# A change to a kernel

A Trainium2 kernel in Tile. Each change is traced through the code before it is run; then its result is given, and at the end why.

## The inputs

From the reference program:

~~~python
D_MODEL = 1024
BATCH = 1
SEQ = 256
DEPTH = 1
GRID_W = 64
CTX_LEN = 256
HEAD_DIM = 64
A_HEADS = 8
A_KV_HEADS = 2
A_GROUP = A_HEADS // A_KV_HEADS
A_WIDTH = A_HEADS * HEAD_DIM
B_HEADS = 4
B_V_DIM = 2 * HEAD_DIM
B_WIDTH = B_HEADS * B_V_DIM
N_BRANCH = 2
A_Q_COLS = A_HEADS * HEAD_DIM
A_KV_COLS = A_KV_HEADS * HEAD_DIM
B_QK_COLS = B_HEADS * 2 * HEAD_DIM
IN_SPLIT = [A_Q_COLS, A_KV_COLS, A_KV_COLS, B_QK_COLS, B_QK_COLS, B_WIDTH, D_MODEL, D_MODEL]
IN_COLS = sum(IN_SPLIT)
IN_OFFSETS = [int(v) for v in np.cumsum(IN_SPLIT)[:-1]]
ROPE_THETA = 10000.0
AXIS_PAIRS = HEAD_DIM // 4
Q_BLOCK = 128
N_EXPERTS = 32
TOP_K = 4
D_EXPERT = D_MODEL
SWIGLU_LIMIT = 7.0
SWIGLU_ALPHA = 1.702
MOE_BLOCK = 128
N_MOD = 6
EPS = 1e-6
SUBLN_EPS = 1e-5
N_HEADS_SB = 8
N_HEADS_FOX = 8
N_HEADS_MOBA = 8
BRANCH_WIDTH = 8 * HEAD_DIM
N_BRANCH_2 = 3
D_FF = 4 * D_MODEL
MOBA_BLOCK = 256
MOBA_TOPK = 3
MOBA_Q_CHUNK = 32
RMS_EPS = 1e-6
NEG_INF = -1e30
FORGET_BIAS_INIT = 2.0
def setup_inputs(seed=0):
    out = dict(first_inputs(seed))
    for name, value in second_inputs(seed + 1).items():
        if name != "x":
            out[name + "_2"] = value
    return out
def setup_inputs(seed=0):
    import zlib
    import numpy as np
    out = dict(_drawn_inputs(seed))
    spreads = {}
    factors = {'norm_attn': 4.557,
     'q_norm_a': 8.0,
     'k_norm_a': 8.0,
     'q_norm_b': 6.902,
     'k_norm_b': 7.443,
     'lambda_q1': 4.374,
     'lambda_q2': 181.104,
     'lambda_k2': 4.676,
     'subln_b': 3.871,
     'router_b': 3.994,
     'b_gate': 8.0,
     'b_up': 8.0,
     'b_down': 8.0,
     'norm_mix_2': 4.473,
     'norm_mlp_2': 9.299,
     'norm_final_2': 19.997}
    for name, (base, spread) in spreads.items():
        noise = np.random.default_rng([zlib.crc32(name.encode()), seed]).standard_normal(out[name].shape)
        drawn = base * np.exp(spread * noise) if base else spread * noise
        out[name] = __import__('jax').numpy.asarray(drawn.astype(out[name].dtype))
    for name, factor in factors.items():
        out[name] = (out[name] * factor).astype(out[name].dtype)
    return out
~~~

## The kernel

This version passes the check below. Parts that the changes do not touch are left out, as marked.

~~~python
from contextlib import ExitStack
import numpy as np
import concourse.bass as bass
import concourse.tile as tile
from concourse import mybir
F32 = mybir.dt.float32
F32R = mybir.dt.float32r
BF = mybir.dt.bfloat16
I32 = mybir.dt.int32
U32 = mybir.dt.uint32
AF = mybir.ActivationFunctionType
OP = mybir.AluOpType
AX = mybir.AxisListType
PSUM = bass.MemoryType.PSUM
D = 1024
T = 256
NE = 32
CAP = 64
NPAIR = NE // 2
# ... lines 20 to 40 left out
    after = (p[:, None] > p[None, :]).astype(np.float32)
# ... lines 42 to 64 left out
def build(tc, I, out, dbg=None, stop=None):
# ... lines 66 to 68 left out
    def pool(name, bufs=1, st=None, **kw):
# ... lines 70 to 77 left out
    def at(name):
# ... lines 79 to 82 left out
    whp = pool("whp", bufs=3)
# ... lines 84 to 87 left out
    sl = {k: I[k][0] for k in (
        "x", "ctx", "w_ada", "w_in", "w_oa", "w_ob", "w_out", "router_w", "w_gate", "w_up", "w_down",
        "b_gate", "b_up", "b_down", "w_in_2", "w_branch_2", "w_out_2", "w_up_2", "w_down_2")}
# ... lines 91 to 107 left out
    ada_src = [sl["w_ada"][:, 2048 * g:2048 * g + 2048].rearrange("(k p) n -> p k n", p=128) for g in range(3)]
# ... lines 109 to 114 left out
    def add_oab(key, c0):
        oa, ob = sl["w_oa"], sl["w_ob"]
# ... lines 117 to 124 left out
    def add_first(s):
        for kk in range(4):
            src = sl["w_ada"][256 * kk:256 * kk + 256, 0:2048].rearrange("(k p) (f h n) -> p k f h n", p=128, f=2, h=2)
# ... lines 128 to 133 left out
    qa_src = feat(sl["w_in"], 0, 512)
    add(("qa", 0), qa_src[:, 0:4])
    add(("kva", 0), feat(sl["w_in"], 512, 256))
    add_first(1)
    add(("qa", 1), qa_src[:, 4:8])
    add_cols("kb", sl["w_in"], 1280, (1, 1))
    add_cols("qb", sl["w_in"], 768, (1, 1))
    add_cols("vb", sl["w_in"], 1792, (1, 1))
    for c in range(4):
        add_cols(("g1", c), sl["w_in"], 2304 + 512 * c, ((1, 1), (2, 2), (2, 1), (1, 0))[c])
# ... lines 144 to 146 left out
    add_cols(("wo", 0), sl["w_out"], 0)
    add_cols(("wo", 1), sl["w_out"], 512)
    def add_exp(nm, p, h):
        for jh in range(2):
            for ab in range(2):
                add((nm, p, h, jh, ab), feat(sl["w_" + nm][2 * p + ab], 512 * h, 512)[:, 4 * jh:4 * jh + 4])
    for p in range(NPAIR + 1):
        if p < NPAIR:
# ... lines 155 to 159 left out
        if p < NPAIR:
            add_exp("gate", p, 1)
            add_exp("up", p, 1)
    for n, c0 in (("a", 0), ("b", 1536), ("c", 3080)):
        add_cols(("k2", n), sl["w_in_2"], c0 + 512)
        add_cols(("q2", n), sl["w_in_2"], c0)
        add_cols(("v2", n), sl["w_in_2"], c0 + 1024)
    for n in range(3):
        for h in range(2):
            add_cols(("g2", n, h), sl["w_in_2"], 4616 + 1024 * n + 512 * h)
        add_rows(("br", n), sl["w_branch_2"][n], 0)
    add_cols(("wo2", 0), sl["w_out_2"], 0)
    add_cols(("wo2", 1), sl["w_out_2"], 512)
    for c in range(9):
        if c < 8:
            add_cols(("fu", c), sl["w_up_2"], 512 * c)
        if c > 0:
            add_rows(("fd", c - 1), sl["w_down_2"], 512 * (c - 1))
    nxt = [0]
    live = {}
# ... lines 180 to 235 left out
            wl = whp.tile([128, 1024], F32, name="wl", tag="wl")
# ... lines 237 to 321 left out
    x_sb = keep.tile([128, 2, D], F32, name="x_sb")
# ... lines 323 to 326 left out
    gm_b = keep.tile([128, D], F32, name="gm_b")
# ... lines 328 to 332 left out
    b3 = {nm: keep.tile([96, D], BF, name=nm + "3") for nm in ("b_gate", "b_up")}
# ... lines 334 to 340 left out
    def part_rstd(parts, out=None):
        ss = small.tile([128, 2], F32, name="ss", tag="ss")
        V.tensor_tensor(ss, parts[:, :, 0], parts[:, :, 1], op=OP.add)
        return rsqrt(ss, 2, 1.0 / D, 1e-6, out)
# ... lines 345 to 356 left out
    def row_rstd(src):
# ... lines 358 to 361 left out
        return rsqrt(ss, 2, 1.0 / D, 1e-6)
# ... lines 363 to 386 left out
    def body():
# ... lines 388 to 397 left out
        nc.sync.dma_start(out=x_sb, in_=sl["x"].rearrange("(t p) d -> p t d", p=128))
# ... lines 399 to 406 left out
        nc.sync.dma_start(out=xc, in_=sl["ctx"].rearrange("(t p) d -> p t d", p=128))
# ... lines 408 to 507 left out
        ga_b = p1.tile([128, D], F32, name="ga_b")
# ... lines 509 to 678 left out
        def attend_b():
# ... lines 680 to 694 left out
            def trans(u):
# ... lines 696 to 700 left out
                at_ = pp.tile([128, 4, 128], F32, name="at", tag="pt")
# ... lines 702 to 791 left out
        at("proj")
# ... lines 793 to 809 left out
        nc.scalar.dma_start(out=rw, in_=sl["router_w"].rearrange("(j p) n -> p j n", p=128))
        nc.scalar.dma_start(out=rbr, in_=I["router_b"])
        for nm in ("b_gate", "b_up"):
            o = b3[nm]
            t = big("bt")
            u = t[:, 1024:].bitcast(BF)[:96, :D]
            t = t[:96, :D]
            for k in range(3):
                nc.sync.dma_start(out=t[32 * k:32 * k + 32], in_=sl[nm])
# ... lines 819 to 836 left out
        at("attn")
# ... lines 838 to 842 left out
        for h in range(2):
# ... lines 844 to 861 left out
            for b in range(2):
                j = 4 * h + 2 * b
                m1 = pp.tile([128, 2, T], F32, name="m1", tag="pexp")
                m2 = pp.tile([128, 2, T], F32, name="m2", tag="pexp1")
                V.scalar_tensor_tensor(out=m1, in0=tg[0][:, j:j + 2], scalar=1.0, in1=pso[b], op0=OP.add, op1=OP.mult)
                V.scalar_tensor_tensor(out=m2, in0=tg[1][:, j:j + 2], scalar=1.0, in1=psq[b], op0=OP.add, op1=OP.mult)
                V.tensor_tensor(m1, m1, m2, op=OP.add)
# ... lines 869 to 909 left out
        at("x1")
# ... lines 911 to 914 left out
        at("x2")
        block2()
    def moe(pl, parts):
        ph = phase()
        m1 = pool("m1", st=ph)
        m2 = pool("m2", bufs=2, st=ph)
# ... lines 921 to 933 left out
        eq = m2.tile([128, 2, 4, 32], F32, name="teq", tag="sc")
# ... lines 935 to 945 left out
        with nc.allow_low_precision(reason="at most one of the four is 1, the others are 0"):
# ... lines 947 to 952 left out
        V.scalar_tensor_tensor(out=pos, in0=pp_, scalar=1.0, in1=sel_b, op0=OP.add, op1=OP.mult)
        V.tensor_scalar(out=pos, in0=pos, scalar1=-1.0, scalar2=None, op0=OP.add)
        def token_weights():
            V.tensor_reduce(out=sm[:, :, 0], in_=pr, axis=AX.X, op=OP.add)
            V.reciprocal(sm[:, :, 1], sm[:, :, 0])
            V.tensor_tensor(pr, pr, sm[:, :, 1:2].to_broadcast([128, 2, 4]), op=OP.mult)
            V.tensor_tensor(eq, eq, pr.unsqueeze(3).to_broadcast([128, 2, 4, 32]), op=OP.mult)
            V.tensor_reduce(out=wt, in_=eq.rearrange("p t k e -> p t e k"), axis=AX.X, op=OP.add)
            dump("wt", wt)
            t = m1.tile([128, 2, 32], F32, name="w3t")
            V.tensor_copy(w3[:, :, 0], wt)
            V.tensor_tensor(t, wt, w3[:, :, 0], op=OP.subtract)
            V.tensor_copy(w3[:, :, 1], t)
            V.tensor_tensor(t, t, w3[:, :, 1], op=OP.subtract)
            V.tensor_copy(w3[:, :, 2], t)
        pairs = {}
        def prep1(p):
            gr = m2.tile([128, 2, 2, CAP], F32, name="gr", tag="gr")
            for tt in range(2):
                for e in range(2):
                    V.tensor_scalar(out=gr[:, tt, e], in0=iota, scalar1=pos[:, tt, 2 * p + e:2 * p + e + 1],
                                    scalar2=rr[:, tt:tt + 1], op0=OP.is_equal, op1=OP.mult)
            gb = m2.tile([128, 2, 2, CAP], BF, name="gb", tag="gb")
            V.tensor_tensor(gb, iota.unsqueeze(1).unsqueeze(1).to_broadcast([128, 2, 2, CAP]),
                            pos[:, :, 2 * p:2 * p + 2].unsqueeze(3).to_broadcast([128, 2, 2, CAP]), op=OP.is_equal)
            pairs[p] = dict(gr=gr, gb=gb)
        def prep2(p):
            d = pairs[p]
            xg = m2.tile([128, 8, 2 * CAP], F32, name="xg", tag="xg")
            n = 2 if p == 0 else 4
            for g in range(8 // n):
                ps = bank("a", shape=(128, n, 2 * CAP))
                for k in range(n):
                    j = n * g + k
                    for tt in range(2):
                        PE.matmul(ps[:, k], x_sb[:, tt, 128 * j:128 * j + 128],
                                  d["gr"][:, tt].rearrange("p e s -> p (e s)"), start=tt == 0, stop=tt == 1)
                for k in range(n):
                    j = n * g + k
                    if g % 2:
                        V.tensor_scalar(out=xg[:, j], in0=ps[:, k], scalar1=abm[:, 0, j:j + 1],
                                        scalar2=abm[:, 1, j:j + 1], op0=OP.mult, op1=OP.add)
                    else:
                        S.activation(xg[:, j], ps[:, k], AF.Identity, bias=abm[:, 1, j:j + 1],
                                     scale=abm[:, 0, j:j + 1])
            d["xg"] = xg
        def prep3(p):
            d = pairs[p]
            gb = d["gb"].rearrange("p t e s -> p t (e s)")
            ps = bank("a", dt=BF, shape=(128, T))
            for tt in range(2):
                PE.transpose(ps[:, 128 * tt:128 * tt + 128], gb[:, tt], identb)
            sc = m2.tile([128, T], F32, name="sc", tag="sc")
            V.tensor_copy(r32(sc), ps)
            pw = bank("a", shape=(128, 3, 32))
            for tt in range(2):
                PE.matmul(pw.rearrange("p a e -> p (a e)"), gb[:, tt], w3[:, tt].rearrange("p a e -> p (a e)"),
                          start=tt == 0, stop=tt == 1)
            ws = m2.tile([128, 1], F32, name="ws", tag="ws")
            for ab in range(2):
                V.tensor_reduce(out=ws[64 * ab:64 * ab + 64], in_=pw[64 * ab:64 * ab + 64, :, 2 * p + ab],
                                axis=AX.X, op=OP.add)
            d["sc"] = sc
            d["ws"] = ws
        ov = m1.tile([128, 96], F32, name="ov")
        oidx = m1.tile([128, 96], F32, name="oidx")
        nov = m1.tile([128, 1], I32, name="nov")
        def count_blocks():
            pc = bank("a", shape=(128, 32))
            for tt in range(2):
                PE.matmul(pc, ones_b, sel_b[:, tt], start=tt == 0, stop=tt == 1)
            V.tensor_tensor(ov.rearrange("p (k e) -> p k e", k=3), pc.unsqueeze(1).to_broadcast([128, 3, 32]),
                            ebase.rearrange("p (k e) -> p k e", k=3), op=OP.is_gt)
            V.tensor_tensor_scan(out=oidx, data0=ones[:, 0:96], data1=ov, initial=0.0, op0=OP.mult, op1=OP.add)
            V.tensor_copy(nov, oidx[:, 95:96])
            V.tensor_tensor(oidx, oidx, ov, op=OP.subtract)
        prep1(0)
        count_blocks()
        prep2(0)
        w3 = m1.tile([128, 2, 3, 32], BF, name="w3")
# ... lines 1033 to 1046 stand in the diff
                    PE.matmul(acc[tt][h], wtt[:, 128 * tt:128 * tt + 128], bd[:, 512 * h:512 * h + 512],
                              start=False, stop=False)
        for tt in range(2):
            for h in range(2):
                PE.matmul(acc[tt][h], kh[0:32, 384:512], kh[0:32], start=True, stop=False)
        tc.keep_in_program_order(S.preload_act_table_set("sigmoid_and_others"))
        state = {}
        def expert_mm(nm, p, h, lhs, bias):
            ps = bank("a")
            if bias is not None:
                PE.matmul(ps, sel3[:, 2 * p:2 * p + 2].rearrange("p e s -> p (e s)"),
                          b3[bias][:, 512 * h:512 * h + 512], start=True, stop=False)
            for jh in range(2):
                w = [live[(nm, p, h, jh, ab)].rearrange("p (j n) -> p j n", j=4) for ab in range(2)]
                for jj in range(4):
                    j = 4 * jh + jj
                    for ab in range(2):
                        PE.matmul(ps[64 * ab:64 * ab + 64], lhs(j, ab), w[ab][:, jj],
                                  start=bias is None and j == 0, stop=j == 7)
                for ab in range(2):
                    free((nm, p, h, jh, ab))
            return ps
        def xg_of(p):
            xg = pairs[p]["xg"]
            return lambda j, ab: xg[:, j, 64 * ab:64 * ab + 64]
        def gate(p, h):
            ps = expert_mm("gate", p, h, xg_of(p), "b_gate")
            gs = whp.tile([128, 1024], F32, name="gs", tag="wh")
            g_, s_ = gs[:, 0:512], gs[:, 512:1024]
            V.tensor_scalar(out=g_, in0=ps, scalar1=7.0, scalar2=None, op0=OP.min)
            S.activation(s_, g_, AF.Sigmoid, scale=1.702)
            V.tensor_tensor(g_, g_, s_, op=OP.mult)
            state["g", p, h] = g_
        def up(p, h):
            ps = expert_mm("up", p, h, xg_of(p), "b_up")
            u_ = m2.tile([128, 512], F32, name="e2", tag="e2")
            V.tensor_scalar(out=u_, in0=ps, scalar1=7.0, scalar2=-7.0, op0=OP.min, op1=OP.max)
            V.scalar_tensor_tensor(out=u_, in0=u_, scalar=1.0, in1=state.pop(("g", p, h)), op0=OP.add, op1=OP.mult)
            state["a", p, h] = u_
        def trans(p, h):
            a = state.pop(("a", p, h))
            if h == 0:
                state["at", p] = m2.tile([128, 8, 128], F32, name="at", tag="at")
            ps = bank("a", shape=(128, 4, 128))
            for i in range(4):
                PE.transpose(ps[:, i], a[:, 128 * i:128 * i + 128], ident)
            S.copy(state["at", p][:, 4 * h:4 * h + 4], ps)
        def down(p, h):
            at_ = state["at", p]
            ps = expert_mm("down", p, h, lambda j, ab: at_[:, j, 64 * ab:64 * ab + 64], None)
            ws = pairs[p]["ws"]
            y = whp.tile([128, 1024], F32, name="y", tag="wl")
            yh, yl = y[:, 0:512], y[:, 512:1024]
            split_out(yh, yl, ps, ws)
            state["y", p, h] = (yh, yl)
        def scatter(p):
            sc = pairs[p]["sc"]
            for h in range(2):
                yh, yl = state.pop(("y", p, h))
                for tt in range(2):
                    st_ = r32(sc[:, 128 * tt:128 * tt + 128])
                    PE.matmul(acc[tt][h], st_, r32(yh), start=False, stop=False)
                    PE.matmul(acc[tt][h], st_, r32(yl), start=False, stop=p == NPAIR - 1)
        it = m1.tile([128, 1], F32, name="it")
        G.memset(it, 0.0)
        def overflow():
            nv = nc.values_load(nov[0:1, 0:1], min_val=0, max_val=16)
            with tc.For_i(0, nv, 1):
                oh = m1.tile([128, 96], F32, name="oh")
                eb = m1.tile([128, 8], F32, name="eb")
                V.scalar_tensor_tensor(out=oh, in0=oidx, scalar=it, in1=ov, op0=OP.is_equal, op1=OP.mult)
                jk = m1.tile([128, 96], F32, name="jk")
                V.scalar_tensor_tensor(out=jk, in0=oh, scalar=1.0, in1=eid, op0=OP.mult, op1=OP.mult,
                                       accum_out=eb[:, 0:1])
                V.scalar_tensor_tensor(out=jk, in0=oh, scalar=1.0, in1=ebase, op0=OP.mult, op1=OP.mult,
                                       accum_out=eb[:, 1:2])
                V.tensor_scalar(out=it, in0=it, scalar1=1.0, scalar2=None, op0=OP.add)
                ei = m1.tile([1, 1], I32, name="ei")
                V.tensor_copy(ei, eb[0:1, 0:1])
                ev = nc.sync.value_load(ei[0:1, 0:1], min_val=0, max_val=NE - 1)
                one = m1.tile([128, 32], F32, name="one")
                V.tensor_scalar(out=one, in0=iota[:, :32], scalar1=eb[:, 0:1], scalar2=None, op0=OP.is_equal)
                jk2 = m1.tile([128, 32], F32, name="jk2")
                for tt in range(2):
                    V.scalar_tensor_tensor(out=jk2, in0=one, scalar=1.0, in1=pos[:, tt], op0=OP.mult, op1=OP.mult,
                                           accum_out=eb[:, 2 + tt:3 + tt])
                    V.scalar_tensor_tensor(out=jk2, in0=one, scalar=1.0, in1=wt[:, tt], op0=OP.mult, op1=OP.mult,
                                           accum_out=eb[:, 4 + tt:5 + tt])
                    V.tensor_scalar(out=eb[:, 2 + tt:3 + tt], in0=eb[:, 2 + tt:3 + tt], scalar1=eb[:, 1:2], scalar2=None,
                                    op0=OP.subtract)
                gr = m2.tile([128, 2, CAP], F32, name="gr", tag="gr")
                gw = m2.tile([128, 2, CAP], F32, name="gw", tag="gb")
                for tt in range(2):
                    V.tensor_scalar(out=gr[:, tt], in0=iota, scalar1=eb[:, 2 + tt:3 + tt],
                                    scalar2=rr[:, tt:tt + 1], op0=OP.is_equal, op1=OP.mult)
                    V.tensor_scalar(out=gw[:, tt], in0=iota, scalar1=eb[:, 2 + tt:3 + tt],
                                    scalar2=eb[:, 4 + tt:5 + tt], op0=OP.is_equal, op1=OP.mult)
                ps = bank("a", shape=(128, 8, CAP))
                for j in range(8):
                    for tt in range(2):
                        PE.matmul(ps[:, j], x_sb[:, tt, 128 * j:128 * j + 128], gr[:, tt], start=tt == 0, stop=tt == 1)
                xo = m2.tile([128, 8, CAP], F32, name="xo", tag="xg")
                V.tensor_tensor(xo, ps, abm[:, 0].unsqueeze(2).to_broadcast([128, 8, CAP]), op=OP.mult)
                V.tensor_tensor(xo, xo, abm[:, 1].unsqueeze(2).to_broadcast([128, 8, CAP]), op=OP.add)
                sw = m2.tile([64, T], F32, name="sw", tag="gr")
                ps = bank("a", shape=(64, T))
                for tt in range(2):
                    PE.transpose(ps[:, 128 * tt:128 * tt + 128], gw[:, tt], ident)
                V.tensor_copy(sw, ps)
                def block_mm(nm, lhs, h):
                    ps = bank("a", shape=(64, 512))
                    for q in range(4):
                        w = whp.tile([128, 1024], F32, name="wh", tag="wh").rearrange("p (k n) -> p k n", k=2)
                        src = sl["w_" + nm][bass.ds(ev, 1)].rearrange("o (j p) n -> p (o j) n", p=128)
                        nc.sync.dma_start(out=w, in_=src[:, 2 * q:2 * q + 2, 512 * h:512 * h + 512])
                        for k in range(2):
                            j = 2 * q + k
                            PE.matmul(ps, lhs(j), w[:, k], start=j == 0, stop=j == 7)
                    return ps
                def block_bias(nm, h):
                    t = whp.tile([64, 512], F32, name="bb", tag="wl")
                    nc.sync.dma_start(out=t, in_=sl[nm][bass.ds(ev, 1), 512 * h:512 * h + 512].to_broadcast([64, 512]))
                    return t
                ato = m2.tile([128, 8, CAP], F32, name="ato", tag="at")
                for h in range(2):
                    ps = block_mm("gate", lambda j: xo[:, j], h)
                    bt = block_bias("b_gate", h)
                    g_ = m2.tile([64, 512], F32, name="e2", tag="e2")
                    V.tensor_tensor(g_, ps, bt, op=OP.add)
                    V.tensor_scalar(out=g_, in0=g_, scalar1=7.0, scalar2=None, op0=OP.min)
                    s_ = whp.tile([64, 512], F32, name="s_", tag="wl")
                    S.activation(s_, g_, AF.Sigmoid, scale=1.702)
                    V.tensor_tensor(g_, g_, s_, op=OP.mult)
                    ps = block_mm("up", lambda j: xo[:, j], h)
                    bt = block_bias("b_up", h)
                    u_ = whp.tile([64, 512], F32, name="u_", tag="wl")
                    V.tensor_tensor(u_, ps, bt, op=OP.add)
                    V.tensor_scalar(out=u_, in0=u_, scalar1=7.0, scalar2=-7.0, op0=OP.min, op1=OP.max)
                    V.scalar_tensor_tensor(out=u_, in0=u_, scalar=1.0, in1=g_, op0=OP.add, op1=OP.mult)
                    ps = bank("a", shape=(128, 4, CAP))
                    for i in range(4):
                        PE.transpose(ps[:, i], u_[:, 128 * i:128 * i + 128], ident[:64, :64])
                    V.tensor_copy(ato[:, 4 * h:4 * h + 4], ps)
                for h in range(2):
                    s = slice(512 * h, 512 * h + 512)
                    ps = block_mm("down", lambda j: ato[:, j], h)
                    y_ = whp.tile([64, 512], F32, name="y_", tag="wl")
                    V.tensor_copy(y_, ps)
                    for tt in range(2):
                        PE.matmul(acc[tt][h], sw[:, 128 * tt:128 * tt + 128], y_, start=False, stop=False)
        overflow()
        for p in range(NPAIR + 1):
            if p == NPAIR:
                set_room(5)
            if p < NPAIR:
                gate(p, 0)
            if p > 0:
                trans(p - 1, 1)
            if p < NPAIR:
# ... lines 1206 to 1212 stand in the diff
            if p < NPAIR:
                trans(p, 0)
                if p + 1 < NPAIR:
                    prep1(p + 1)
                gate(p, 1)
            if p > 0:
                scatter(p - 1)
            if p < NPAIR:
                if p + 1 < NPAIR:
                    prep2(p + 1)
                up(p, 1)
                if p + 1 < NPAIR:
                    prep3(p + 1)
        for h in range(2):
            for tt in range(2):
                s = slice(512 * h, 512 * h + 512)
                t = m2.tile([128, 512], F32, name="e2", tag="e2")
                V.tensor_tensor(t, acc[tt][h], gm_b[:, s], op=OP.mult)
                V.tensor_tensor(x_sb[:, tt, s], x_sb[:, tt, s], t, op=OP.add)
        ph.close()
    def block2():
        ph = phase()
        q1 = pool("q1", st=ph)
        q2 = pool("q2", bufs=2, st=ph)
        q3 = pool("q3", bufs=3, st=ph)
        limit[0] = len(quarters)
        hi_t = q1.tile([128, 8, T], F32, name="hi_t")
        lo_t = q1.tile([128, 8, T], F32, name="lo_t")
        after = q1.tile([128, 128], F32, name="after")
        nc.scalar.dma_start(out=after, in_=I["k_after"])
        km = q1.tile([128, 2816], BF, name="km")
        nc.scalar.dma_start(out=km, in_=I["k_mix"])
        mask_b, rel_b = km[:, 0:384], km[:, 384:768]
        slope_b = km[:, 768:1792].rearrange("p (h n) -> p h n", h=8)
        pick_b = km[:, 1792:2816].rearrange("p (h n) -> p h n", h=8)
        fw = q1.tile([128, 8, 8], F32, name="fw")
        nc.scalar.dma_start(out=fw, in_=feat(sl["w_in_2"], 3072, 8))
        bf_ = q1.tile([8, 1], F32, name="bf_")
        nc.scalar.dma_start(out=bf_, in_=I["b_forget_2"].rearrange("o e -> e o"))
        pre = tc.keep_in_program_order(S.preload_act_table_set("natural_log_exp_and_others"))
        last_ln = [None]
        for g in range(4):
            feat_split(g, cols[:, 32:40], hi_t, lo_t)
        parts = new_parts()
        for h in range(2):
            for tt in range(2):
                part_sq(parts, tt, h, x_sb[:, tt, 512 * h:512 * h + 512])
        r2 = q1.tile([128, 2], F32, name="r2")
        part_rstd(parts, r2)
        rbc = q1.tile([128, T], F32, name="rbc")
        def spread():
            rd = q1.tile([128, 2, 128], F32, name="rd")
            V.tensor_copy(rd, r2.unsqueeze(2).to_broadcast([128, 2, 128]))
            ps = bank("b", shape=(128, T))
            for tt in range(2):
                PE.matmul(ps[:, 128 * tt:128 * tt + 128], rd[:, tt], ident, start=tt == 0, stop=tt == 1)
            S.copy(rbc, ps)
        bg.extend([lambda: None, lambda: None, spread])
        rbc2 = rbc.unsqueeze(1).to_broadcast([128, 2, T])
        dump("h2", hi_t)
        tiles2 = [(lambda j, s=slice(128 * tt, 128 * tt + 128): hi_t[:, j, s],
                   lambda j, s=slice(128 * tt, 128 * tt + 128): lo_t[:, j, s]) for tt in range(2)]
        kqv = {}
        def project(n):
            kv = big("kv")
            kt = kv[:, :1024].rearrange("p (i t) -> p i t", i=4)
            vt = kv[:, 1024:].rearrange("p (a n) -> p a n", a=2)
            qt = q2.tile([128, 4, T], F32, name="qt", tag="qt")
            ps = [bank("a", shape=(128, 2, T)) for _ in range(2)]
            dense_feat(("k2", n), hi_t, lo_t, ps)
            for b in range(2):
                V.tensor_tensor(kt[:, 2 * b:2 * b + 2], ps[b], rbc2, op=OP.mult)
            ps = [bank("a", shape=(128, 2, T)) for _ in range(2)]
            dense_feat(("q2", n), hi_t, lo_t, ps)
            for b in range(2):
                V.scalar_tensor_tensor(out=qt[:, 2 * b:2 * b + 2], in0=ps[b], scalar=0.125, in1=rbc2,
                                       op0=OP.mult, op1=OP.mult)
            ps = [bank("a") for _ in range(2)]
            dense_tok(("v2", n), tiles2, ps, 512)
            for tt in range(2):
# ... lines 1293 to 1481 left out
        at("o2")
# ... lines 1483 to 1499 left out
        at("x3")
# ... lines 1501 to 1530 left out
        nf = big("nf")[:, :D]
        nc.scalar.dma_start(out=nf, in_=I["norm_final_2"].unsqueeze(0).to_broadcast([128, D]))
# ... lines 1533 to 1557 left out
_INS = ['x', 'c', 'ctx', 'c_ctx', 'w_ada', 'b_ada', 'norm_attn', 'w_in', 'q_norm_a', 'k_norm_a', 'q_norm_b',
        'k_norm_b', 'lambda_q1', 'lambda_k1', 'lambda_q2', 'lambda_k2', 'subln_b', 'w_oa', 'w_ob', 'w_out',
        'norm_mlp', 'router_w', 'router_b', 'w_gate', 'b_gate', 'w_up', 'b_up', 'w_down', 'b_down',
        'norm_mix_2', 'w_in_2', 'b_forget_2', 'w_branch_2', 'w_out_2', 'norm_mlp_2', 'w_up_2', 'w_down_2',
        'norm_final_2']
def kernel(**inputs):
# ... lines 1564 to 1571 left out
    out = nc.dram_tensor("out_0_dram", (1, T, D), F32, kind="ExternalOutput").ap()
# ... lines 1573 to 1576 left out
~~~

## The check

Each version is built for the chip and then run in the instruction-level simulator with its race detector on. The run must end, and the outputs must be finite and agree with the reference within bounds. A version can fail by a data race, a semaphore race, a deadlock, NaN or inf, wrong values, a read of memory that it has not written, or a refusal by the build. The simulator fills memory that was never written with NaN and refuses most reads of bytes that still belong to an earlier tile. Tile gives a tile its slot at its first write; tiles of one tag take their slots in the order in which the code first writes them, while other ready work may be reordered; a deadlock over slots is found when the kernel is built. The race detector takes semaphore waits and drains, with what follows from them, as order. Queue order serves between TensorE's matmuls and transposes, except in the row-tile case below; on another engine it does not order a compute instruction's write after an earlier compute instruction's read, whatever the distance. It also counts as data races, when nothing orders them, two engines on one PSUM bank and 32-partition quadrant, reads included; two matmuls from different row tiles of one tiling mode into one bank and quadrant; and two Pool instructions in which different Q7 cores both read or both write the same 16 partitions, the cores being counted from each operand's start partition. A wait on an engine's compute instruction covers its earlier compute instructions. Most reads of SBUF or PSUM bytes last written under another tensor's name are refused, padding included.

## Change 1, to the kernel above

~~~diff
--- before.py
+++ after.py
@@ -1033,14 +1033,14 @@
         token_weights()
         sel3 = m1.tile([96, NE, CAP], BF, name="sel3")
         nc.scalar.dma_start(out=sel3, in_=I["k_sel"].rearrange("p (e s) -> p e s", e=NE))
-        bd = m2.tile([32, D], F32, name="bd", tag="at")
-        nc.scalar.dma_start(out=bd, in_=sl["b_down"])
         acc = [[bank("b") for _ in range(2)] for _ in range(2)]
-        def start_sums():
+        def down_bias():
+            bd = m2.tile([32, D], F32, name="bd", tag="xg")
+            nc.scalar.dma_start(out=bd, in_=sl["b_down"])
             pt = bank("a", shape=(32, T))
             for tt in range(2):
                 PE.transpose(pt[:, 128 * tt:128 * tt + 128], wt[:, tt], ident)
-            wtt = m2.tile([32, T], F32, name="wtt", tag="e2")
+            wtt = m2.tile([32, T], F32, name="wtt", tag="sc")
             V.tensor_copy(wtt, pt)
             for tt in range(2):
                 for h in range(2):
@@ -1206,7 +1206,8 @@
                 up(p, 0)
             if p == 0:
                 prep3(0)
-                start_sums()
+            if p == NPAIR - 1:
+                down_bias()
             if p > 0:
                 down(p - 1, 0)
                 down(p - 1, 1)
~~~

### Trace

1. The diff, hunk by hunk.
 - The top-level `bd` in tag "at" of `m2`, and its DMA, are removed.
 - `start_sums` becomes `down_bias`. It makes `bd` [32,1024] F32 in tag "xg", loads it on the ACT queue, and makes `wtt` [32,256] F32 in tag "sc" instead of "e2".
 - The call moves from trip p=0, after `prep3(0)`, to trip p=15 (`NPAIR - 1`), before `down(14, ...)`.
 - The four `acc` banks, the `pt` bank and all matmul flags stay the same.

2. Accumulation flags. `PE.matmul(acc[tt][h], kh[0:32, 384:512], kh[0:32], start=True, stop=False)` stands outside the function and before `overflow()`, so it still opens each acc bank once. The bias matmul uses `start=False`, and so do the scatters. Does a later bias change the sum? It is one more addend, placed before `scatter(15)` with `stop=p == NPAIR - 1`. The order of addends changes only rounding. This closes on the flags.

3. Tag "at" loses a tile: `state["at", p]` and `ato` remain. Tag "e2" loses `wtt` as well. Removing these only frees slots, and no remaining line reads the old `bd`. Closed.

4. `bd` in tag "xg", with `m2 = pool("m2", bufs=2, st=ph)`.
 - Size: xg is 8*128*4 = 4096 bytes per partition and `bd` is 1024*4 = 4096, so there is no growth.
 - Trips: `prep2(0)` writes xg0 in the prologue, trip 0 writes xg1, trip 7 writes xg8 and trip 14 writes xg15 through `prep2(p + 1)`. In trip 15 no further xg is written.
 - At `down_bias` xg15 is live, being read by `gate(15,1)` and `up(15,1)`. The last read of xg14 is `up(14,1)` in trip 14, which needs nothing from `down_bias`.
 So `bd` takes the slot of xg14 after that read. The DMA goes from DRAM to SBUF on an HWDGE queue and is legal. Closed.

5. `wtt` in tag "sc": 256*4 = 1024 bytes, equal to `sc`, so space holds. Who holds the two slots when it is written?
 - `eq` (tag "sc") is finished in `token_weights()`.
 - Trip 0: `prep3(0)` writes sc0, and at the end `prep3(1)` writes sc1. Both slots are taken.
 - Trip 1: `scatter(0)` reads sc0, then `prep3(2)` writes sc2 into that slot.
 - Trip 8: `scatter(7)` reads sc7, then `prep3(9)` writes sc9.
 - Trip 14: `scatter(13)` reads sc13, then `prep3(15)` writes sc15.
 On entry to trip 15 the slots hold sc14 and sc15.

6. In trip 15 the order is `gate(15,0)`, `trans(14,1)`, `up(15,0)`, `down_bias()`, `down(14,0)`, `down(14,1)`, `trans(15,0)`, `gate(15,1)`, `scatter(14)`. The first write of `wtt` is `V.tensor_copy(wtt, pt)`. It needs a free "sc" slot. Sc14 is released only after its reader `PE.matmul(acc[tt][h], st_, r32(yh), ...)` in `scatter(14)`. Sc15 is released after `scatter(15)` in trip 16, later still.

7. Could reordering bring `scatter(14)` ahead of the `wtt` copy? Its operands come from `down(14, ...)`, whose weights, `at` and `ws` do not need `wtt`, so those could go first. But `scatter(14)` writes `acc[tt][h]`, and `down_bias` writes the same four tiles earlier in the code, with `wtt[:, 128 * tt:128 * tt + 128]` as operand. Write-after-write on one tile is a tracked dependency, so `scatter(14)` stays behind the bias matmuls.

8. The cycle: the `wtt` copy waits for the release of sc14. That waits for `scatter(14)`, which waits for the bias matmuls into acc. Those read `wtt` and wait for its copy. No third slot exists in `m2`, so no schedule breaks it. In the old placement `wtt` used "e2", outside this cycle.

9. Remaining places. `pt` is a bank filled by transposes of `wt`, which `token_weights()` writes before. `wtt` lies in SBUF and is copied by VectorE from PSUM, which the Trainium skill allows. Reuse of a slot under another name is ordered by the release. No race or unwritten read appears.

10. Weighing: the bias arithmetic, `bd` and the operands hold. The "sc" tag is short by one slot at trip 15, and the cycle through `acc` is certain on every schedule. The forecast is a deadlock over slots, found while the kernel is built and before any simulation.

Verdict before the run: it deadlocks (chance of passing: 4 in 100).

### Result

The version deadlocked.

~~~text
DeadlockException: Deadlock detected!
Tile wtt_6954 (needed by I-6955, InstTensorCopy from kernel.py::1044) is waiting for a slot of tag 'sc' of pool 'm2' (bufs=2); all of that tag's slots are held by sc_6636, sc_6876.
Tile y_7133 (needed by I-7134, InstActivation from kernel.py::385) is waiting for a slot of tag 'wl' of pool 'whp' (bufs=3); all of that tag's slots are held by y_6985, y_7013, y_7113.
If the tiles on a line above must be live at the same time, raise bufs= for their tag or give some of them another tag.
  line 1574, in kernel: with _tile.TileContext(nc) as tc:
~~~

## Trying a fix

Steps 6 to 8 found it: `wtt_6954` is the bias copy, `sc_6636` and `sc_6876` are sc14 and sc15. `y_7133`, from `down(15, 1)`, is a consequence: stalled `scatter(14)` retains `y_6985` and `y_7013`. The repair needs a slot freed without any `scatter`; "e2" supplies one.

~~~diff
--- before.py
+++ after.py
@@ -1041,5 +1041,5 @@
             for tt in range(2):
                 PE.transpose(pt[:, 128 * tt:128 * tt + 128], wt[:, tt], ident)
-            wtt = m2.tile([32, T], F32, name="wtt", tag="sc")
+            wtt = m2.tile([32, T], F32, name="wtt", tag="e2")
             V.tensor_copy(wtt, pt)
             for tt in range(2):
~~~

In trip 15 the "e2" slots hold the results of `up(14, 1)` and `up(15, 0)`. The first is released by `trans(14, 1)`, earlier in the code and independent of the bias, so `wtt` fits; `up(15, 1)` later takes the slot freed by `trans(15, 0)`. The 1024 bytes fit in 2048, and the space total stays. Remaining risks are the left-out placement of `wt` and the 32-row matmuls now standing between 128-row scatters; both look small. Chance of passing: 90 in 100.

The patched version passed the check.

The passing run confirms that moving `wtt` to tag "e2" cures the fault for the check; the patched version was not run on a chip. The forecast's "takes the slot freed by `trans(15, 0)`" is too definite: the bias matmuls free `wtt`'s own slot, which `up(15, 1)` may take as well. Its "needs a slot freed without any `scatter`" is too strict: only a slot whose release waits for the bias is ruled out. A third "sc" slot, if SBUF has room for it, would also break the cycle, since `scatter(13)` comes before the bias. Given up is the change's new tag for `wtt`; the late bias and `bd` in "xg" remain. The placement of `wt` was left open as a left-out line.

## Why change 1 failed

The rule is Tile's slot rule: a tile's first write waits until a slot of its tag is released, so the reader that releases it must not depend on that same write. The check states that tiles of one tag are first written in code order and that a deadlock over slots is found at the build. Before the change, `wtt` used tag "e2" in trip 0, so its copy waited for no `scatter`.

On a chip. The build stops while the instructions are being ordered, so no program exists and nothing reaches a chip.

The trace in hindsight. Steps 5 to 8 decided it: two held "sc" slots, `scatter(14)` kept behind the bias by `acc`, and the bias waiting for `wtt`. The recount agrees: `bd` and `xg` 4096 bytes, `wtt` and `sc` 1024 bytes. The trace did not mention the 'wl' line. Step 4's claim that `bd` fits tag "xg" is borne out, because the patched version keeps that tag. Step 2's doubt over the moved addend is settled too: the patched version runs the bias at the same trip. Step 2 takes the `kh` operand on trust, as the lines that make it are left out.

To carry over. When a tile moves to another tag inside a software-pipelined loop, list which tiles hold that tag's slots at the new place, and check whether the reader that frees one must follow, through a shared accumulator or any other dependency, the work that needs the new tile.
